# A change to a kernel

A Trainium2 kernel in Tile. Each change is traced through the code before it is run; then its result is given, and at the end why.

## The inputs

From the reference program:

~~~python
D_MODEL = 1024
BATCH = 1
SEQ = 1024
DEPTH = 2
GRID_W = 64
CTX_LEN = 256
N_FOURIER_GROUPS = 4
FOURIER_GROUP_DIM = D_MODEL // 8
FOURIER_WIDTH = N_FOURIER_GROUPS * FOURIER_GROUP_DIM
N_SGU_HEADS = 4
SGU_HEAD_DIM = D_MODEL // 8
SGU_WIDTH = N_SGU_HEADS * SGU_HEAD_DIM
CHUNK = 128
EVEN_IN_WIDTH = FOURIER_WIDTH + 2 * SGU_WIDTH
EVEN_OUT_WIDTH = FOURIER_WIDTH + SGU_WIDTH
NA_HEADS = 16
NA_HEAD_DIM = D_MODEL // NA_HEADS
WIN_H = 8
WIN_W = 16
D_FF = 2816
CONV_W = 3
N_MOD = 6
EPS = 1e-6
NEG_INF = -1e30
N_EVEN = (DEPTH + 1) // 2
N_ODD = DEPTH // 2
kernel_name = "hybrid_fourier_sgu_natten_dit"
_drawn_inputs = setup_inputs
def setup_inputs(seed: int = 0) -> dict:
    key = jax.random.key(seed)
    ks = jax.random.split(key, 24)
    nrm = jax.random.normal
    D = D_MODEL
    return {
        "x": nrm(ks[0], (BATCH, SEQ, D), jnp.float32),
        "c": nrm(ks[1], (BATCH, D), jnp.float32),
        "ctx": nrm(ks[2], (BATCH, CTX_LEN, D), jnp.float32),
        "c_ctx": nrm(ks[3], (D,), jnp.float32),
        "norm1_g": 1.0 + 0.1 * nrm(ks[4], (DEPTH, D), jnp.float32),
        "norm2_g": 1.0 + 0.1 * nrm(ks[5], (DEPTH, D), jnp.float32),
        "ada_w": 0.5 * D ** -0.5 * nrm(ks[6], (DEPTH, D, N_MOD * D), jnp.float32),
        "ada_b": 0.02 * nrm(ks[7], (DEPTH, N_MOD * D), jnp.float32),
        "even_w_in": D ** -0.5 * nrm(ks[8], (N_EVEN, D, EVEN_IN_WIDTH), jnp.float32),
        "even_w_s": CHUNK ** -0.5 * nrm(ks[9], (N_EVEN, N_SGU_HEADS, CHUNK, CHUNK), jnp.float32),
        "even_b_s": 1.0 + 0.1 * nrm(ks[10], (N_EVEN, N_SGU_HEADS, CHUNK), jnp.float32),
        "even_w_out": EVEN_OUT_WIDTH ** -0.5 * nrm(ks[11], (N_EVEN, EVEN_OUT_WIDTH, D), jnp.float32),
        "odd_w_qkv": D ** -0.5 * nrm(ks[12], (N_ODD, D, 3 * D), jnp.float32),
        "odd_q_g": 1.0 + 0.1 * nrm(ks[13], (N_ODD, NA_HEAD_DIM), jnp.float32),
        "odd_k_g": 1.0 + 0.1 * nrm(ks[14], (N_ODD, NA_HEAD_DIM), jnp.float32),
        "odd_rpb": 0.1 * nrm(ks[15], (N_ODD, NA_HEADS, 2 * WIN_H - 1, 2 * WIN_W - 1), jnp.float32),
        "odd_w_o": D ** -0.5 * nrm(ks[16], (N_ODD, D, D), jnp.float32),
        "ffn_w_up": D ** -0.5 * nrm(ks[17], (DEPTH, D, 2 * D_FF), jnp.float32),
        "ffn_conv_w": CONV_W ** -0.5 * nrm(ks[18], (DEPTH, CONV_W, D_FF), jnp.float32),
        "ffn_conv_b": 0.02 * nrm(ks[19], (DEPTH, D_FF), jnp.float32),
        "ffn_w_down": D_FF ** -0.5 * nrm(ks[20], (DEPTH, D_FF, D), jnp.float32),
    }
def setup_inputs(seed=0):
    import zlib
    import numpy as np
    out = dict(_drawn_inputs(seed))
    spreads = {}
    factors = {'ctx': 2.769,
     'even_b_s': 3.456,
     'odd_q_g': 8.0,
     'odd_k_g': 8.0,
     'odd_rpb': 29.066,
     'ffn_conv_b': 8.0}
    for name, (base, spread) in spreads.items():
        noise = np.random.default_rng([zlib.crc32(name.encode()), seed]).standard_normal(out[name].shape)
        drawn = base * np.exp(spread * noise) if base else spread * noise
        out[name] = __import__('jax').numpy.asarray(drawn.astype(out[name].dtype))
    for name, factor in factors.items():
        out[name] = (out[name] * factor).astype(out[name].dtype)
    return out
~~~

## The kernel

This version passes the check below. Parts that the changes do not touch are left out, as marked.

~~~python
import math
from contextlib import ExitStack
import concourse.bass as bass
import concourse.tile as tile
from concourse import mybir
from concourse.masks import make_identity
from concourse._compat import with_exitstack
F32 = mybir.dt.float32
F32R = mybir.dt.float32r
AF = mybir.ActivationFunctionType
ALU = mybir.AluOpType
PSUM = bass.MemoryType.PSUM
P = 128
D = 1024
KD = D // P
NL = 1024
NCX = 256
# ... lines 18 to 25 left out
ROWS = 16
CB = 8
PASSES = ((0, 0), (0, 1), (1, 0))
# ... lines 29 to 40 left out
class Squares:
    def __init__(self, net, pool):
        self.net, self.lasts, self.n = net, {}, 0
        self.acc = f32(net.t(pool, [P, 2, net.width // 2], "act", F32R, bufs=4)).rearrange("p a b -> p (a b)")
# ... lines 45 to 48 left out
    def add(self, k, b, x):
        self.n += 1
        self.lasts[b] = self.tmp[self.n % 2][:, :x.shape[1]]
        self.net.sq_add(k, self.cols(b), x, self.lasts[b])
    def get(self, b):
        return self.cols(b), self.lasts[b]
class Ffn:
# ... lines 56 to 67 left out
        self.net, self.nc, self.layer, self.xs, self.slabs, self.pool = net, net.nc, layer, xs, slabs, pool
        self.halves = HALVES[len(xs) - 1]
        self.w2 = net.width // 2
        self.acts, self.wds, self.raw, self.slots, self.hf = {}, {}, {}, {}, {}
# ... lines 72 to 74 left out
        self.sq = Squares(net, pool)
    def t(self, shape, tag, dtype=F32, bufs=None):
        return self.net.t(self.pool, shape, tag, dtype, bufs)
# ... lines 78 to 82 left out
        lo = i // 14 * h.step
        return self.slabs[i % 14][:, lo:lo + h.n]
    def begin(self):
# ... lines 86 to 89 left out
        first = {x: self.t([P, 2, 4, P], "wd", F32R, 4) for x in ("A00", "S1", "S4", "S2")}
# ... lines 91 to 96 left out
        self.first, self.busy = (self.up_weights(0, first), first), False
        for x in ("load0", "load1", "s", "A00", "S2", "S1", "S4", "A01", "S3"):
            self.first[0][x]()
    def scaled(self, s, i, k, o, r):
        nc, net = self.nc, self.net
        st, lo, n, c = self.halves[s].fresh[i]
# ... lines 103 to 105 left out
    def first_norm(self, i):
        st, lo, n, c = self.halves[0].fresh[i]
# ... lines 108 to 114 left out
        for i, (st, lo, n, c) in enumerate(self.halves[1].fresh):
# ... lines 116 to 126 left out
    def operands(self, s):
# ... lines 128 to 131 left out
        def split(op, j, x):
            net.split(self.part(s, op, j, 0), self.part(s, op, j, 1), x)
# ... lines 134 to 164 left out
    def up_weights(self, f, slots):
# ... lines 166 to 168 left out
        raw = {}
        def load(i):
            t = net.t(net.wpool, [P, KD, P], "wr", bufs=2)
            lo = i * DFF + f * P
            nc.sync.dma_start(t, up[:, lo:lo + P].rearrange("(k p) n -> p k n", p=P))
            raw[f"A{i}0"], raw[f"A{i}1"] = t[:, 0:4], t[:, 4:8]
# ... lines 175 to 177 left out
        def split(name):
            x = raw[name]
            net.split(slots[name][:, 0], slots[name][:, 1], x, nc.gpsimd if self.busy and name in self.POOL else None)
            if name == "A00":
                op(raw["A10"], x, raw["A10"], ALU.subtract)
                op(x, raw["S1"], x, ALU.subtract)
                raw["S3"], raw["S2"] = raw["A10"], x
            if name == "S1":
                op(x, raw["A01"], raw["S2"], ALU.subtract)
                raw["S4"] = x
# ... lines 188 to 190 left out
    def fetch(self, j):
        raw = self.t([P, 2, 512], "wrd")
        f, lo = j // 2 * 2, j % 2 * 512
        self.nc.sync.dma_start(raw, self.net.a["ffn_w_down"][self.layer][f * P:(f + 2) * P, lo:lo + 512]
                               .rearrange("(t p) n -> p t n", p=P))
        self.raw[j] = raw
    def down_weights(self, j):
        raw = self.raw.pop(j)
# ... lines 199 to 203 left out
    def up(self, s, f, hooks, downs, prep, beside):
# ... lines 205 to 227 left out
        cw, layer = net.convw[self.layer], self.layer
# ... lines 229 to 237 left out
        def add(o, x, y):
            nc.vector.tensor_tensor(o, x, y, ALU.add)
# ... lines 240 to 249 left out
        todo = [("P1", lambda: nc.scalar.activation(c00, x["P1"], AF.Copy)),
# ... lines 251 to 284 left out
    def down(self, s, j, d, blocks=None):
# ... lines 286 to 288 left out
        for lo, m in blocks or self.blocks(s):
            pd = net.t(net.ps, [P, 512], "pq")[:, :m]
            for i, f in enumerate(fs):
                for pi, (wp, sp) in enumerate(PASSES):
                    nc.tensor.matmul(pd, self.wds[j][i][:, wp, d % 4], self.acts[f][:, sp, lo:lo + m],
                                     start=(i == 0 and pi == 0), stop=(i == len(fs) - 1 and pi == 2))
            for st, t0, num, c in h.live:
                a, b = max(lo, c), min(lo + m, c + num)
                if a < b:
                    x = self.xs[st][d][:, t0 + a - c:t0 + b - c]
                    nc.vector.scalar_tensor_tensor(x, pd[:, a - lo:b - lo], net.mod[:, self.layer, st, 5, d:d + 1], x,
                                                   ALU.mult, ALU.add)
    def run(self, hooks, beside, early, done):
# ... lines 302 to 307 left out
        for s, norm in ((0, self.ahead()), (1, beside)):
            if s == 1:
                next(beside, None)
            for f in range(NF):
                self.up(s, f, hooks, [lambda d=d, j=f - 2: self.down(s, j, j % 2 * 4 + d) for d in range(4)]
                        if 2 <= f < NF - 1 else [], lambda: prep(f),
                        {i: lambda: next(norm, None) for i in self.BESIDE.get(f, ())})
                hooks = {}
            side = self.operands(1) if s == 0 else early()
            for d in range(4, KD):
                self.down(s, NF - 3, d)
                next(side, None)
            prep(NF)
            for b, block in enumerate(self.blocks(s) if s else [None]):
                for d in range(KD):
                    self.down(s, NF - 2 + d // 4, d, block and [block])
                    if s:
                        if d == 0:
                            for _ in side:
                                pass
                        done(d, b)
                    elif d % 3 == 0:
                        next(side, None)
            for _ in side:
                pass
class Net:
    def __init__(self, ctx, tc, a):
        self.ctx, self.tc, self.nc, self.a = ctx, tc, tc.nc, a
        self.uid = 0
    def nm(self, s):
        self.uid += 1
        return f"{s}_{self.uid}"
    def t(self, pool, shape, tag, dtype=F32, bufs=None):
        if bufs is None:
            bufs = self.psbufs.get(tag)
        kw = {} if bufs is None else {"bufs": bufs}
        return pool.tile(shape, dtype, tag=tag, name=self.nm(tag), **kw)
# ... lines 345 to 356 stand in the diff
        order = list(order)
        hooks = hooks or {}
        if by_block:
            for i, s in enumerate(srcs):
                some = [(w, outs[i:i + 1]) for w, outs in items if len(outs) > i]
                for it in [some] if not apart or i + 1 < len(srcs) else [[x] for x in some]:
                    self.proj(it, [s], order, hooks=hooks if i == 0 else None)
            return
        for ki, k in enumerate(order):
            for w, outs in items:
                for pi, (wp, sp) in enumerate(PASSES):
                    for s, o in zip(srcs, outs):
                        nc.tensor.matmul(o, w(wp, k), s(k, sp),
                                         start=(ki == 0 and pi == 0),
                                         stop=(ki == len(order) - 1 and pi == 2))
            if ki in hooks:
                hooks[ki]()
    def mm3(self, out, l, r, first=True, last=True):
        nc = self.nc
        for i, (a, b) in enumerate(PASSES):
            nc.tensor.matmul(out, l[a], r[b], start=(first and i == 0), stop=(last and i == 2))
    def columns(self, pool, name, parts):
# ... lines 379 to 381 left out
        for i, (ap, row, col) in enumerate(parts):
            (nc.sync if i % 2 == 0 else nc.scalar).dma_start(r[row:row + ap.shape[0], col:col + ap.shape[1]], ap)
            n = max(n, row + ap.shape[0])
        def rest():
            pt = self.t(self.ps, [P, 512], "pq")
            nc.tensor.transpose(pt[:, :n], r[:n, :], self.ident[:n, :n])
            c = self.t(self.cpool, [P, n], name)
            nc.vector.tensor_copy(c, pt[:, :n])
            return c
        return rest
    def setup(self, pool):
# ... lines 393 to 402 left out
        self.sT = self.t(self.apool, [P, KD, 32], "sT")
        nc.gpsimd.memset(self.sT, 0.0)
        self.ones = self.t(cp, [P, 1], "ones")
        nc.gpsimd.memset(self.ones, 1.0 / D)
        self.eps = self.t(cp, [P, 1], "eps")
        nc.gpsimd.memset(self.eps, EPS)
        self.mod = self.t(cp, [P, 2, 2, NMOD, KD], "mod")
        self.gs = self.t(cp, [P, 2, 2, 2, KD], "gs")
        def early():
            c = k1()
            nc.scalar.activation(self.sT[:, :, 0], c[:, 0:8], AF.Silu)
            nc.scalar.activation(self.sT[:, :, 1], c[:, 8:16], AF.Silu)
            self.n1g, self.n2g, self.convb = c[:, 16:32], c[:, 32:48], c[:, 48:92]
            self.adab = k2()
        def late():
            parts = [(a["ffn_conv_w"][0].rearrange("w (k p) -> (w k) p", p=P), 0, 0)]
            for i, g in enumerate(("odd_q_g", "odd_k_g")):
# ... lines 420 to 425 left out
            nc.vector.tensor_scalar(self.qg, c3[:, 66:67], -(HD ** -0.5), None, ALU.mult)
            blk = self.t(pool, [P, P], "rows", bufs=2)
            nc.gpsimd.memset(blk, 0.0)
            nc.gpsimd.memset(blk[0:HD, 0:HD], 1.0 / HD)
            nc.gpsimd.memset(blk[HD:P, HD:P], 1.0 / HD)
            self.blk = self.t(cp, [P, P], "blk", F32R)
            nc.vector.tensor_copy(self.blk, blk)
        return early, late
    def ada(self, layer, j, room):
# ... lines 435 to 444 stand in the diff
        nc.vector.tensor_copy(m, acc[:, 0:256])
        tr = self.t(self.ps, [P, 512], "pq")
        for b in range(2):
            nc.tensor.transpose(tr[:, b * P:(b + 1) * P], m[:, b * P:(b + 1) * P], self.ident)
        trv = tr[:, 0:256].rearrange("p (b q s) -> p s q b", b=2, q=4)
        bias = self.adab[:, layer * 48 + j * 8:layer * 48 + j * 8 + 8].rearrange("p (q b) -> p q b", b=2)
# ... lines 451 to 462 stand in the diff
        for i in range(n):
            nc.tensor.matmul(pm[:, i * P:(i + 1) * P], col[:, i:i + 1].broadcast_to([P, P]), self.ident,
                             start=True, stop=True)
        return pm[:, :n * P]
    def colsum(self, x):
        n = x.shape[1] // P
        pm = self.t(self.ps, [P, 512], "pq")
        for i in range(n):
            self.nc.tensor.matmul(pm[:, i:i + 1], x[:, i * P:(i + 1) * P], self.ones, start=True, stop=True)
        return pm[:, :n]
    def sq_add(self, k, acc, x, tmp):
        nc = self.nc
        nc.scalar.activation(acc if k == 0 else tmp, x, AF.Square)
        if 0 < k < KD - 1:
            nc.gpsimd.tensor_tensor(acc, acc, tmp, ALU.add)
    def presum(self, acc):
        pre = self.t(self.cpool, [P, 8], "pre", bufs=3)[:, :acc.shape[1] // P]
        self.nc.vector.tensor_copy(pre, self.colsum(acc))
        return pre
    def rstd_col(self, pre, last):
# ... lines 483 to 485 left out
        nc.vector.tensor_tensor(col, self.colsum(last), pre, ALU.add)
# ... lines 487 to 489 left out
    def spread_to(self, out, col):
        for i in range(0, col.shape[1], 4):
            n = min(4, col.shape[1] - i)
            pm = self.spread(col[:, i:i + n], n)
            self.nc.scalar.activation(out[:, i * P:i * P + pm.shape[1]], pm, AF.Copy)
    def finish(self, mats, srcs, order, update, ffn, acc, square):
        queue, cols, left = [], {}, []
        seq = (0, 2, 1) if len(srcs) == 3 else (0, 1)
        for b in seq:
            for e, w, outs in mats:
                self.proj([(w, [outs[b]])], [srcs[b]], order, hooks=queue.pop(0) if queue else None)
# ... lines 501 to 503 left out
            def sums(b=b):
                with self.tc.high_priority():
                    a, last = acc(b)
                    cols[b] = self.rstd_col(self.presum(a), last)
            def rest(b=b):
                with self.tc.high_priority():
                    self.spread_to(acc(b)[0], cols[b])
                ffn.first_norm(b // 2)
                if b == seq[-2]:
                    left.append(ffn.operands(0))
                    for _ in range(4):
                        next(left[0])
# ... lines 516 to 521 left out
    def norm_block(self, xs, r, hs, layer, n, s, scratch, pool=False):
# ... lines 523 to 545 left out
        for st, x, lo, n, c, ho in ((0, xl, 0, 512, 0, self.lat), (0, xl, 512, 512, 512, self.lat + 512),
                                    (1, xc, 0, NCX, NL, 0)):
# ... lines 548 to 552 left out
        tag, bufs = ("hs", 14) if i < 7 else ("hx", 2)
        return [self.t(self.hpool, [P, self.width], tag, F32R, bufs=bufs) for _ in range(2)]
    def xl(self):
# ... lines 556 to 558 left out
    def srcs(self, h, ctx):
        cols = [slice(self.lat + lo, self.lat + lo + 512) for lo in (0, 512)] + [slice(0, NCX)] * ctx
        return [lambda k, p, c=c: h[k][p][:, c] for c in cols]
    def even(self, h, ada, spill, ws, hooks, close):
# ... lines 563 to 565 left out
        srcs = self.srcs(h, True)
# ... lines 567 to 585 left out
        first = go(8, 9, ws=ws, hooks=hooks)
        ws = [self.weights(w_in[:, 10 * P:11 * P])]
        spill()
        with tc.tile_pool(name="sgu", bufs=1) as pool:
            def gelu_v(g, pl, pc):
# ... lines 591 to 593 left out
                def rest():
                    tl = self.t(self.ps, [P, NL], "ps")
                    tcx = self.t(self.ps, [P, 512], "pq")
                    for i in range(10):
                        o = tl[:, i * P:(i + 1) * P] if i < 8 else tcx[:, (i - 8) * P:(i - 7) * P]
                        nc.tensor.transpose(o, vt[:, i * P:(i + 1) * P], self.ident)
                    vl, vc = self.xl(), self.xc()
                    nc.scalar.activation(vl, tl, AF.Copy)
                    nc.vector.tensor_copy(vc, tcx[:, 0:NCX])
                    sq = self.t(pool, [P, NL + NCX], "vt", bufs=2)
                    nc.scalar.activation(sq[:, 0:NL], tl, AF.Square)
                    nc.scalar.activation(sq[:, NL:], tcx[:, 0:NCX], AF.Square)
                    nc.vector.tensor_reduce(ss[:, g, :], sq.rearrange("p (n c) -> p n c", c=P),
                                            mybir.AxisListType.X, ALU.add)
                    v.append((vl, vc))
# ... lines 609 to 615 left out
            def spatial():
                r3()
                for g in range(G):
                    raw = self.t(pool, [P, P], "ut", bufs=2)
# ... lines 620 to 691 left out
    def tables(self, pool):
        nc, a = self.nc, self.a
        def load(name, n, k):
            x = self.t(pool, [P, 2, k, n], name, F32R)
            nc.gpsimd.dma_start(x, a[name].rearrange("q (k p) n -> p q k n", p=P))
            return [[x[:, q, i] for q in range(2)] for i in range(k)]
# ... lines 698 to 704 left out
    def fourier(self, fl, fc, tables, pool):
# ... lines 706 to 710 left out
        streams = [(fl, NL, pl, tabs, altr, altc[:, 0:2], pm[:, 0:P], pm[:, 256:258]),
# ... lines 712 to 718 left out
        for f, L, ps, *_ in streams:
            half = L // 2
# ... lines 721 to 732 left out
        for (f, L, ps, tb, ar, ac, mid, _), es, e in zip(streams, eo, em):
            half = L // 2
# ... lines 735 to 749 left out
        for (f, L, ps, tb, ar, ac, _, end), st, ms in zip(streams, sts, mss):
            half = L // 2
            nt = half // P
            for i in range(2):
                for lt in range(nt):
                    self.mm3(ps[:, i], [st[i][:, q, lt * P:(lt + 1) * P] for q in range(2)],
                             [tb[lt][q][:, i * half:(i + 1) * half] for q in range(2)],
                             first=(lt == 0), last=(lt == nt - 1 and i == 1))
# ... lines 758 to 772 left out
    def headnorm(self, pk, n, g, pool):
        nc = self.nc
        sp = self.t(pool, [P, 2, n], f"hsp{n}", F32R, bufs=1)
# ... lines 776 to 779 left out
        def rest():
            pm = self.t(self.ps, [P, 512], "pq")[:, :n]
            for q in range(2):
                nc.tensor.matmul(pm, self.blk, sp[:, q], start=(q == 0), stop=(q == 1))
            nc.scalar.activation(r, pm, AF.Sqrt, bias=self.eps)
            nc.vector.reciprocal(r, r)
            nc.vector.scalar_tensor_tensor(r, pk, g, r, ALU.mult, ALU.mult)
            return r
# ... lines 788 to 798 left out
    def qkv(self, h, pool, ready, begun):
# ... lines 800 to 819 left out
        def vv(pr, pl, pc):
# ... lines 821 to 824 left out
            def rest():
                o = self.t(pool, [P, 2 * (NL + NCX)], "kvs", F32R, bufs=2)
                ts = [self.t(self.ps, [P, 512], tag) for tag in ("pq", "pq", "pq")]
                for i in range(10):
                    nc.tensor.transpose(ts[i // 4][:, i % 4 * P:(i % 4 + 1) * P], vt[:, i * P:(i + 1) * P], self.ident)
                for x, i0, nt in ((ts[0], 0, 4), (ts[1], 4, 4), (ts[2][:, 0:NCX], 8, 2)):
                    src = x.rearrange("p (i e c) -> p e i c", i=nt, e=2)
                    dst = [o.rearrange("p (e i q c) -> p e i q c", e=2, i=10, q=2)[:, :, i0:i0 + nt, q]
                           for q in range(2)]
                    nc.scalar.activation(dst[0], src, AF.Copy)
                    nc.vector.tensor_tensor(dst[1], src, f32(dst[0]), ALU.subtract)
                nc.sync.dma_start(self.vd[2 * pr:2 * pr + 2].rearrange("e p n -> p e n"),
                                  f32(o).rearrange("p (e n) -> p e n", e=2))
# ... lines 838 to 843 left out
        todo = []
        for pr in range(NPAIR):
            items, outs = [], []
            pc = None
            for which in range(3):
# ... lines 849 to 863 left out
                srcs = self.srcs(h, True)
# ... lines 865 to 871 left out
                todo = []
                for wh, pl, px in outs:
                    todo += qk(pr, wh, pl, px) if wh < 2 else vv(pr, pl, px)
                items, outs = [], []
            ready(pr)
        for f in todo:
            f()
    def bias_setup(self, pool):
# ... lines 880 to 882 left out
        for c0 in range(0, 8, 2):
            e = self.t(pool, [HEADS, 2, 31, 24], "rpe", bufs=1)
            nc.gpsimd.memset(e, 0.0)
            for c in range(2):
                nc.gpsimd.tensor_scalar(e[:, c, 8:23, :], r[:, :, 7 - c0 - c:31 - c0 - c], -1.0, None, ALU.mult)
# ... lines 888 to 890 left out
            yield
# ... lines 892 to 899 left out
    def att_load(self, hd):
        nc = self.nc
        pr, e = hd // 2, hd % 2
# ... lines 903 to 908 left out
        raw = self.t(self.att0, [P, ROWS, 3, 8], "braw")
        nc.sync.dma_start(raw.rearrange("p r k c -> p (r k c)"), self.bd[hd].rearrange("r c x -> (r c) x"))
# ... lines 911 to 914 left out
        for i in range(2):
            nc.sync.dma_start(f32(k[i * HD:(i + 1) * HD]), self.kd[pr, i, sl])
            nc.sync.dma_start(f32(q[i * HD:(i + 1) * HD]), self.qd[pr, 0, sl])
        nc.sync.dma_start(f32(ql), self.qd[pr, 1, sl])
        nc.sync.dma_start(f32(v).rearrange("p i s c -> p (i s c)"), self.vd[hd])
        b = self.bias[e]
        rk = raw.rearrange("p r k c -> p k r c")
        mi = self.mi.rearrange("p (k r c) -> p k r c", k=3, c=8)
        mr = self.mr.rearrange("p (r c) -> p r c", c=8).unsqueeze(1).broadcast_to([P, 2, ROWS, 8])
        for lo, n, k0, m in ((896, 2, 1, mr), (0, 3, 0, mi), (640, 2, 0, mr)):
# ... lines 925 to 931 stand in the diff
        oo, of, todo, wide, scaled, done, first_scores = [], [], [], [], [], [], []
        def keys(cb):
            loc = list(range(max(cb - 1, 0), min(cb + 2, CB)))
            return [8, 9] + loc if cb == CB - 1 else loc + [8, 9]
        def slots(cb):
            u = cb % 2
            ks = [cb + 1, cb - 1, cb] if u else [cb - 1, cb, cb + 1]
            return [k for k in ks if 0 <= k < CB] + [8, 9]
        def scores(hd, cb):
            if cb == 2 and hd + 1 < HEADS:
                tiles[hd + 1] = self.att_load(hd + 1)
            q, ql, k, v, b = tiles[hd]
            ks = keys(cb)
            s = self.t(self.ps, [P, NL], "st")
            c = slice(cb * P, (cb + 1) * P)
            if cb == CB - 1:
                runs = [(0, 8, 2), (256, cb - 1, 2)]
# ... lines 949 to 956 left out
            st[hd, cb] = s[:, runs[0][0]:runs[1][0] + runs[1][2] * P], b
            if cb % 2 == 0:
                first_scores[:] = [s]
        def biasmax(hd, cb):
            s, b = st[hd, cb]
            bo = 896 if cb == 0 else 384 if cb == CB - 1 else 0
            n = s.shape[1]
            t = self.t(pool, [P, 640], "t", bufs=4)
            m = self.t(pool, [P, 1], "m", bufs=4)
            nc.vector.tensor_tensor_reduce(out=t[:, :n], in0=s, in1=b[:, bo:bo + n], scale=1.0, scalar=3.0e38,
                                           op0=ALU.add, op1=ALU.min, accum_out=m)
            st[hd, cb] = t[:, :n], m
# ... lines 969 to 975 stand in the diff
            t, _ = st[hd, cb]
            j, u = cb // 2, cb % 2
            if u == 0:
                ph[hd, j] = self.t(pool, [P, 2, 5, 2, P], "ph", F32R, bufs=2), self.t(self.ps, [P, 512], "tx")
            tl, tx = self.t(self.ps, [P, 512], "tl"), ph[hd, j][1]
            for i, kt in enumerate(slots(cb)):
                src = t[:, keys(cb).index(kt) * P:(keys(cb).index(kt) + 1) * P]
                o = tl[:, i * P:(i + 1) * P] if kt < 8 else tx[:, (2 * (kt - 8) + u) * P:(2 * (kt - 8) + u + 1) * P]
                nc.tensor.transpose(o, src, self.ident)
            n = len(slots(cb)) - 2
            st[hd, cb] = tl[:, :n * P].rearrange("p (k q) -> p k q", q=P), ph[hd, j][0][:, :, 3 - n:3, u]
        def high(hd, cb):
            tl, v = st[hd, cb]
            nc.scalar.activation(v[:, 0], tl, AF.Copy)
        def low(hd, cb):
            tl, v = st.pop((hd, cb))
# ... lines 992 to 1001 left out
        def values(hd, j):
            p = ph.pop((hd, j))[0]
# ... lines 1004 to 1006 left out
            one = [(kt, u) for u, kt in ((0, 2 * j - 1), (1, 2 * j + 2)) if 0 <= kt < CB]
            for n, (kt, i) in enumerate(both[:3]):
                nc.tensor.matmul(po, v[:, kt], p[:, 0, i], start=(n == 0), stop=False)
            for kt, u in one:
# ... lines 1011 to 1016 left out
            st[hd, j, "o"] = po
        def upper(hd, j):
            po = st[hd, j, "o"]
            lo = self.t(pool, [P, 256], "low", bufs=1)
            nc.scalar.activation(lo[HD:P], po[HD:P], AF.Copy)
            st[hd, j, "o"] = po, lo
        def four(ap):
            return ap.rearrange("p (u r c) -> p u r c", u=2, c=8)
        def chunk(t, j):
            return t.rearrange("p (r cb c) -> p cb r c", cb=CB, c=8)[:, 2 * j:2 * j + 2]
        def add(hd, j):
            po, lo = st.pop((hd, j, "o"))
            pr, e = hd // 2, hd % 2
            if e == 0 and j == 0:
                oo.append(self.operand(pr))
                of.append(self.t(self.wpool, [P, NL], "wr", bufs=2))
            nc.vector.tensor_tensor(chunk(of[pr], j)[e * HD:(e + 1) * HD], four(po[0:HD]), four(lo[HD:P]), ALU.add)
            if e == 1:
                rc = self.t(pool, [P, 2, 2], "rc", bufs=4)
                nc.vector.reciprocal(rc, sums[pr][:, 2 * j:2 * j + 2])
                todo.append((pr, j, rc))
        def widen():
            pr, j, rc = todo.pop(0)
# ... lines 1040 to 1042 left out
            wide.append((pr, j, rb))
        def spread(s):
            pr, j, rb = wide.pop()
            for u in range(2):
                nc.tensor.transpose(s[:, 768 + u * P:768 + (u + 1) * P], rb[:, u], self.ident)
            scaled.append((pr, j, s))
        def scale():
            pr, j, s = scaled.pop()
            o = chunk(of[pr], j)
            nc.vector.tensor_tensor(o, o, four(s[:, 768:1024]), ALU.mult)
            done.append((pr, j))
        def split():
            pr, j = done.pop()
            o, h, l = (chunk(t[:, 0:NL], j) for t in (of[pr], oo[pr][0], oo[pr][1]))
            nc.scalar.activation(h, o, AF.Copy)
            nc.gpsimd.tensor_tensor(l, o, f32(h), ALU.subtract)
        order = (('S0', 0), ('w1', 3), ('H0', 1), ('L1', 4), ('R0', 0), ('F0', 2), ('T1', 1), ('E0', 1), ('F1', 2), ('A1', 4), ('T0', 0), ('c0', 2), ('S1', 0), ('X1', 2), ('V1', 3), ('M0', 0), ('w0', 2), ('c1', 2), ('E1', 1), ('Y1', 2))
        unit = dict(S=scores, T=biasmax, E=expo, F=flip, c=high, w=low)
        pair = dict(X=highx, Y=lowx, V=values, L=upper, A=add)
# ... lines 1062 to 1075 stand in the diff
                    elif f[0] == "H":
                        if done:
                            split()
                    elif 0 <= i - lag < n:
                        hd, j = pairs[i - lag]
                        if f[0] in unit:
# ... lines 1082 to 1093 stand in the diff
        dr = tc.dram_tile
        xd = dr([KD, P, NL + NCX], F32, name="xd")
        self.kd = dr([NPAIR, 2, P, NL + NCX], F32, name="kd")
        self.vd = dr([HEADS, P, 20 * HD], F32, name="vd")
        self.qd = dr([NPAIR, 2, P, NL], F32, name="qd")
        self.nd = [dr([KD, P, w // 2], F32, name=f"nd{i}") for i, w in enumerate(WIDTH)]
        self.bd = dr([HEADS, ROWS, 8, 384], F32, name="bd")
        T = NL + NCX
        pool = tc.tile_pool
        self.psbufs = {"ps": 2, "pq": 4}
        self.cpool = self.ctx.enter_context(pool(name="cpool", bufs=1))
        self.wpool = self.ctx.enter_context(pool(name="wpool", bufs=2))
        with tc.using_default_side("right"):
            self.xpool = self.ctx.enter_context(pool(name="xpool", bufs=8))
# ... lines 1108 to 1114 left out
        with tc.using_default_side("right"):
            self.apool = astack.enter_context(pool(name="ada", bufs=1))
        mstack = ExitStack()
        mp = mstack.enter_context(pool(name="mix", bufs=1))
        with pool(name="psa", bufs=2, space=PSUM) as self.ps:
            xl, xc = [self.xl() for _ in range(KD)], [self.xc() for _ in range(KD)]
            sstack = ExitStack()
            sp = sstack.enter_context(pool(name="start", bufs=1))
            early, late = self.setup(mp)
            def load(src, pool, tag, q, bufs=None):
                t = self.t(pool, [P, D], tag, bufs=bufs)
                q.dma_start(t, src)
                return t
            xn = [[load(a["x"][0, i * P:(i + 1) * P, :], self.hpool, "hs", (nc.scalar, nc.sync)[i % 2], 14)
                   for i in range(4)]]
            early()
            acc = self.t(sp, [P, T], "acc")
            h = [self.operand(i) for i in range(KD)]
            blks = self.blocks(xl, xc, h)
            def turn(i, k):
                n = len(xn[i])
                pt = self.t(self.ps, [P, 512], "pq")
                for j in range(n):
                    nc.tensor.transpose(pt[:, j * P:(j + 1) * P], xn[i][j][:, k * P:(k + 1) * P], self.ident)
                if i == 0:
                    nc.vector.tensor_copy(blks[i][2][k], pt[:, :n * P])
                else:
                    nc.scalar.activation(blks[i][2][k], pt[:, :n * P], AF.Copy)
            def rms(i):
                n = len(xn[i])
                ss = self.t(sp, [P, 4], "ssx", bufs=3)[:, :n]
                for j in range(n):
                    junk = self.t(sp, [P, D], "junk", bufs=1)
                    nc.scalar.activation(junk, xn[i][j], AF.Square, accum_out=ss[:, j:j + 1])
                nc.scalar.activation(ss, ss, AF.Sqrt, bias=self.eps, scale=1.0 / D)
                nc.vector.reciprocal(ss, ss)
                nc.scalar.activation(acc[:, blks[i][0]], self.spread(ss, n), AF.Copy)
            def norm(i):
# ... lines 1153 to 1159 stand in the diff
                turn(0, k)
            rms(0)
            for g in (first, self.ada(0, 0, room)):
# ... lines 1163 to 1170 stand in the diff
                    turn(i, k)
                rms(i)
                norm(i)
            hooks = {2: lambda: rest_of(1), 5: lambda: rest_of(2)}
            def spill():
                sstack.close()
                for k in range(KD):
                    nc.sync.dma_start(xd[k, :, 0:NL], xl[k])
# ... lines 1179 to 1186 stand in the diff
            order = (4, 5, 6, 7, 0, 1, 2, 3)
            def operand(k, src):
                y[k] = self.operand(order.index(k))
                for x, lo, n in ((src[0], self.lat, NL), (src[1], 0, NCX)):
                    self.split(y[k][0][:, lo:lo + n], y[k][1][:, lo:lo + n], x)
            for k, src in [(4 + g, b[g]) for g in range(4)] + [(g, f[g]) for g in range(3)]:
                operand(k, src)
            xl, xc, items = [], [], []
            fstack = ExitStack()
            hooks = {1: lambda: next(work), 4: lambda: (next(work), operand(3, f[3]))}
            for d in range(KD):
                x1, x2 = self.xl(), self.xc()
# ... lines 1199 to 1201 left out
                pc = self.t(self.ps, [P, 512], "pq")
                items.append((d, self.weights(a["even_w_out"][0][:, d * P:(d + 1) * P]),
                              [pl[:, 0:512], pl[:, 512:1024], pc[:, 0:NCX]]))
                xl.append(x1)
                xc.append(x2)
                if d == KD - 2:
                    continue
                blks = self.blocks(xl, xc, None)
                def update(e, i, out):
                    c, st, xs, _ = blks[i]
                    nc.vector.scalar_tensor_tensor(xs[e], out, self.mod[:, 0, st, 2, e:e + 1], xs[e],
                                                   ALU.mult, ALU.add)
                if d == KD - 1:
                    for _ in more:
# ... lines 1216 to 1218 left out
                    hooks = self.finish(items, self.srcs(y, True), order, update, ffn, sq.get,
                                        lambda e, i: sq.add(e, i, blks[i][2][e]))
                    break
                self.proj([it[1:] for it in items], self.srcs(y, True), order=order, hooks=hooks)
                if d == 0:
                    fp = fstack.enter_context(pool(name="ffn0", bufs=1))
                    more = rest(chunks[6:], lambda: self.t(fp, [P, D], "wd", bufs=4))
                    hooks = {i: lambda: next(more, None) for i in range(KD)}
                    ffn = Ffn(self, 0, (xl, xc), [t for k in order[:7] for t in y[k]], fp)
                    sq = ffn.sq
                for e, w, outs in items:
                    for i in range(3):
                        update(e, i, outs[i])
                        sq.add(e, i, blks[i][2][e])
                items = []
        self.psbufs = {"pq": 8}
        with pool(name="psb", bufs=2, space=PSUM) as self.ps:
            h = [[ffn.slabs[2 * k + q] for q in range(2)] for k in range(KD - 1)]
            wide, cols = [], []
            def scratch():
                return self.t(fp, [P, 8 * P], "wq", bufs=3)
            def beside():
                e = f32(ffn.act()).rearrange("p a b -> p (a b)")
                acc, tmp = e[:, 0:512], e[:, 512:1024]
# ... lines 1243 to 1247 left out
            def early():
                h.append(self.operand(KD - 1))
                r = self.t(fp, [P, 4, P], "ws", bufs=1).rearrange("p k n -> p (k n)")
                self.spread_to(r, cols[0])
                yield
                with tc.issue_after(ffn.tail.ins):
                    self.norm_block([x[:, 0:508] for x in xl], r[:, 0:508],
                                    [[p[:, NCX:NCX + 508] for p in hk] for hk in h], 1, 0, 0, scratch)
                yield
                wide.extend(f32(ffn.act()).rearrange("p a b -> p (a b)") for _ in range(2))
            late = ([((xl, 448, 384),), ((xl, 768, 256), (xc, 0, NCX))],
                    [((xl, 0, 508, 324, 60),), ((xl, 0, 832, 192, 64), (xc, 1, 0, NCX, 256))])
            def done(d, b):
                o, c = room(d, b), 0
# ... lines 1262 to 1264 left out
                if 0 < d < KD - 1:
                    nc.gpsimd.tensor_tensor(room(0, b), room(0, b), o, ALU.add)
            def room(d, b):
                n = 384 + 128 * b
                if d == 0 or (d == KD - 1 and b == 0):
                    lo = 384 * b if d == 0 else 896
                    return wide[0][:, lo:lo + n]
                return wide[1][:, d % 2 * 648:d % 2 * 648 + n]
            def sums(b):
                cols.append(self.rstd_col(self.presum(room(0, b)), room(KD - 1, b)))
            def norm(b):
                self.spread_to(room(0, b), cols[b + 1])
                for x, st, t0, n, c in late[1][b]:
                    ho = t0 if st else NCX + t0
                    self.norm_block([t[:, t0:t0 + n] for t in x], room(0, b)[:, c:c + n],
                                    [[p[:, ho:ho + n] for p in hk] for hk in h], 1, 0, st, scratch, b == 1)
            ffn.run(hooks, beside(), early, done)
            begun = []
            for b in range(2):
                sums(b)
                begun.append(self.qkv_begin(h, b))
# ... lines 1286 to 1288 left out
            att = ExitStack()
            with tc.using_default_side("right"):
                self.att_begin(att.enter_context(pool(name="att0", bufs=1)))
            first = []
            def ready(pr):
                if pr == 1:
                    first.append(self.att_load(0))
            with pool(name="qkv", bufs=1) as kp:
                self.qkv(h, kp, ready, begun)
        cstack.close()
# ... lines 1299 to 1309 stand in the diff
            def update(e, i, out):
# ... lines 1311 to 1317 stand in the diff
                    continue
                if d == KD - 1:
                    ffn.begin()
                    hooks = self.finish(items, self.srcs(o, False), range(KD), update, ffn, sq.get,
                                        lambda e, i: sq.add(e, i, blks[i][2][e]))
                    break
                self.proj([items[0][1:]], self.srcs(o, False))
                for i in range(2):
                    update(d, i, outs[i])
                    sq.add(d, i, blks[i][2][d])
                items = []
            def emit(d, lo, n):
                m = n // P
                ot = self.t(fp, [P, 8, P], "ot", bufs=2)
                for i0 in range(0, m, 4):
                    i1 = min(i0 + 4, m)
                    pt = self.t(self.ps, [P, 512], "pq")
                    for i in range(i0, i1):
                        nc.tensor.transpose(pt[:, (i - i0) * P:(i - i0 + 1) * P],
                                            xl[d][:, lo + i * P:lo + (i + 1) * P], self.ident)
# ... lines 1338 to 1344 left out
            def early():
                for d in range(KD):
                    emit(d, 0, 384)
                    yield
            def done(d, b):
# ... lines 1350 to 1353 left out
            ffn.run(hooks, iter(()), early, done)
@with_exitstack
def hybrid_backbone_kernel(ctx: ExitStack, tc: tile.TileContext, args, out):
    Net(ctx, tc, args).run(out)
def _constants():
# ... lines 1359 to 1364 left out
    ph = 2 * np.pi * np.outer(c, c) / P
# ... lines 1366 to 1391 left out
def kernel(**inputs):
# ... lines 1393 to 1403 left out
    for i, (shape, dtype) in enumerate(_OUTS):
        dt = _mybir.dt.from_np(_np.dtype(dtype))
        outs.append(nc.dram_tensor(f"out_{i}_dram", shape, dt, kind="ExternalOutput").ap())
# ... lines 1407 to 1410 left out
~~~

## The check

Each version is built for the chip and then run in the instruction-level simulator with its race detector on. The run must end, and the outputs must be finite and agree with the reference within bounds. A version can fail by a data race, a semaphore race, a deadlock, NaN or inf, wrong values, a read of memory that it has not written, or a refusal by the build. The simulator fills memory that was never written with NaN and refuses most reads of bytes that still belong to an earlier tile. Tile gives a tile its slot at its first write; tiles of one tag take their slots in the order in which the code first writes them, while other ready work may be reordered; a deadlock over slots is found when the kernel is built. The race detector takes semaphore waits and drains, with what follows from them, as order. Queue order serves between TensorE's matmuls and transposes, except in the row-tile case below; on another engine it does not order a compute instruction's write after an earlier compute instruction's read, whatever the distance. It also counts as data races, when nothing orders them, two engines on one PSUM bank and 32-partition quadrant, reads included; two matmuls from different row tiles of one tiling mode into one bank and quadrant; and two Pool instructions in which different Q7 cores both read or both write the same 16 partitions, the cores being counted from each operand's start partition. A wait on an engine's compute instruction covers its earlier compute instructions. Most reads of SBUF or PSUM bytes last written under another tensor's name are refused, padding included.

## Change 1, to the kernel above

~~~diff
--- before.py
+++ after.py
@@ -345,12 +345,14 @@
     def split(self, h, l, src, e=None):
         self.nc.scalar.activation(h, src, AF.Copy)
         return (e or self.nc.vector).tensor_tensor(l, src, f32(h), ALU.subtract)
-    def weights(self, src):
-        nc = self.nc
-        raw = self.t(self.wpool, [P, KD, P], "wr", bufs=2)
-        nc.sync.dma_start(raw, src.rearrange("(k p) n -> p k n", p=P))
+    def raw_weights(self, src, tag="wr"):
+        raw = self.t(self.wpool, [P, KD, P], tag, bufs=2)
+        self.nc.sync.dma_start(raw, src.rearrange("(k p) n -> p k n", p=P))
+        return raw
+    def weights(self, src, raw=None, e=None):
+        raw = self.raw_weights(src) if raw is None else raw
         w = self.t(self.wpool, [P, 2, KD, P], "wh", F32R, bufs=2)
-        self.split(w[:, 0], w[:, 1], raw)
+        self.split(w[:, 0], w[:, 1], raw, e)
         return lambda part, k: w[:, part, k, :]
     def proj(self, items, srcs, order=range(KD), by_block=False, hooks=None, apart=False):
         nc = self.nc
@@ -435,10 +437,13 @@
         nc, a = self.nc, self.a
         acc = self.t(self.ps, [P, 512], "pq")
         for k in range(KD):
-            w = room()
-            nc.sync.dma_start(w, a["ada_w"][layer, k * P:(k + 1) * P, j * D:(j + 1) * D])
+            w = [room() for _ in range(2)]
+            for i in range(2):
+                lo = j * D + i * 512
+                self.loaded = nc.sync.dma_start(w[i], a["ada_w"][layer, k * P:(k + 1) * P, lo:lo + 512])
             for q in range(4):
-                nc.tensor.matmul(acc[32 * q:32 * q + 32, 0:256], self.sT[:, k, :], w[:, 256 * q:256 * q + 256],
+                nc.tensor.matmul(acc[32 * q:32 * q + 32, 0:256], self.sT[:, k, :],
+                                 w[q // 2][:, 256 * (q % 2):256 * (q % 2) + 256],
                                  start=(k == 0), stop=(k == KD - 1), tile_position=(0, 32 * q))
             yield
         m = room()[:, 0:256]
@@ -451,12 +456,40 @@
         for s in range(2):
             nc.vector.tensor_tensor(self.mod[:, layer, s, j, :].rearrange("p (q b) -> p q b", b=2),
                                     trv[:, s], bias, ALU.add)
+        self.gains(layer, j, (0, 1))
+    def gains(self, layer, j, streams):
+        nc = self.nc
         if j in (1, 4):
             n = 0 if j == 1 else 1
             g = (self.n1g if n == 0 else self.n2g)[:, layer * 8:layer * 8 + 8]
-            for s in range(2):
+            for s in streams:
                 nc.vector.scalar_tensor_tensor(self.gs[:, layer, n, s, :], self.mod[:, layer, s, j, :], 1.0, g,
                                                ALU.add, ALU.mult)
+    def ada_sums(self, layer, j, room):
+        nc, a = self.nc, self.a
+        acc = room()
+        for half in range(2):
+            x = acc[:, half * 512:half * 512 + 512]
+            lo = j * D + half * 512
+            for k in range(0, KD, 2):
+                w = room().rearrange("p (t n) -> p t n", t=2)
+                nc.sync.dma_start(w, a["ada_w"][layer, k * P:(k + 2) * P, lo:lo + 512].rearrange("(t p) n -> p t n", p=P))
+                for i in range(2):
+                    c = self.sT[:, k + i, 0:1]
+                    if k + i == 0:
+                        nc.vector.tensor_scalar(x, w[:, i], c, None, ALU.mult)
+                    else:
+                        nc.vector.scalar_tensor_tensor(x, w[:, i], c, x, ALU.mult, ALU.add)
+                yield
+        def rest():
+            tr = self.t(self.ps, [P, 512], "pq")
+            for e in range(KD):
+                nc.tensor.matmul(tr[:, e:e + 1], acc[:, e * P:(e + 1) * P], self.ones, start=True, stop=True)
+            b = layer * 48 + j * 8
+            nc.vector.scalar_tensor_tensor(self.mod[:, layer, 0, j, :], tr[:, 0:KD], float(D),
+                                           self.adab[:, b:b + 8], ALU.mult, ALU.add)
+            self.gains(layer, j, (0,))
+        return rest
     def spread(self, col, n):
         nc = self.nc
         pm = self.t(self.ps, [P, 512], "pq")
@@ -925,7 +958,7 @@
             nc.gpsimd.tensor_tensor(b[:, lo:lo + n * P].rearrange("p (k r c) -> p k r c", k=n, c=8),
                                     rk[:, k0:k0 + n], m, ALU.add)
         return q, ql, k, v, b
-    def attention(self, pool, first):
+    def attention(self, pool, first, xl):
         nc = self.nc
         self.att1 = pool
         tiles, st, ph, sums = {0: first}, {}, {}, {}
@@ -969,7 +1002,7 @@
         def expo(hd, cb):
             t, m = st[hd, cb]
             pr, e = hd // 2, hd % 2
-            if e == 0 and cb == 0:
+            if e == 0 and cb == 0 and pr > 0:
                 sums[pr] = self.t(pool, [P, CB, 2], "sums", bufs=2)
             nc.scalar.activation(t, t, AF.Exp, bias=m, scale=-1.0, accum_out=sums[pr][:, cb, e:e + 1])
         def flip(hd, cb):
@@ -1062,14 +1095,24 @@
         pairs = [(hd, j) for hd in range(HEADS) for j in range(CB // 2)]
         n = len(pairs)
         engines = mybir.EngineType
+        proj = []
+        sums[0] = self.t(pool, [P, CB, 2], "sums", bufs=2)
+        def project(k):
+            if k == 0:
+                proj.append(self.t(self.ps, [P, NL], "st"))
+            w, out = proj
+            for pi, (wp, sp) in enumerate(PASSES):
+                for i, src in enumerate(self.srcs(oo, False)):
+                    nc.tensor.matmul(out[:, i * 512:(i + 1) * 512], w(wp, k), src(k, sp),
+                                     start=(k == 0 and pi == 0), stop=(k == KD - 1 and pi == 2))
         with self.tc.manual_schedule(engines={engines.PE, engines.DVE, engines.Activation}):
             for i in range(n + max(lag for _, lag in order)):
-                if i % 2 == 1 and todo and not wide:
+                if (i % 2 == 1 or i >= n) and todo and not wide:
                     widen()
                 for f, lag in order:
                     if f[0] == "R":
-                        if i < n and wide and i % 2 == 0:
-                            spread(first_scores[0])
+                        if wide and (i >= n or i % 2 == 0):
+                            spread(first_scores[0] if i < n else self.t(self.ps, [P, NL], "st"))
                     elif f[0] == "M":
                         if scaled:
                             scale()
@@ -1082,12 +1125,27 @@
                             unit[f[0]](hd, 2 * j + int(f[1]))
                         else:
                             pair[f[0]](hd, j)
-            while todo or wide:
+                if i == n - 12:
+                    raw = self.raw_weights(self.a["odd_w_o"][0][:, 0:P], "wh")
+                if i == n - 1:
+                    proj.append(self.weights(None, raw, nc.gpsimd))
+                if i == n:
+                    project(0)
+                elif i > n:
+                    project(2 * (i - n) - 1)
+                    if i < n + 4:
+                        project(2 * (i - n))
+            while done or todo or wide:
+                if done:
+                    split()
+                    continue
                 if not wide:
                     widen()
                 spread(self.t(self.ps, [P, NL], "st"))
                 scale()
                 split()
+            project(KD - 1)
+            nc.vector.scalar_tensor_tensor(xl[0], proj[1], self.mod[:, 1, 0, 2, 0:1], xl[0], ALU.mult, ALU.add)
         return oo
     def run(self, out):
         nc, tc, a = self.nc, self.tc, self.a
@@ -1153,7 +1211,7 @@
                 c, st, xs, hs = blks[i]
                 self.norm_block(xs, acc[:, c], hs, 0, 0, st, lambda: self.t(sp, [P, 512], "nt", bufs=4))
             def room():
-                return self.t(mp, [P, D], "adaw", bufs=3)
+                return self.t(mp, [P, 512], "adaw", bufs=6)
             first = self.ada(0, 1, room)
             for k in range(KD):
                 next(first)
@@ -1163,8 +1221,9 @@
                 for _ in g:
                     pass
             w = [self.weights(a["even_w_in"][0][:, g * P:(g + 1) * P]) for g in (8, 9)]
-            for lo, n, src in ((0, 4, a["x"][0, 512:]), (4, 2, a["ctx"][0])):
-                xn.append([load(src[i * P:(i + 1) * P], sp, f"xn{lo + i}", nc.sync) for i in range(n)])
+            with tc.issue_after(self.loaded.ins):
+                for lo, n, src in ((0, 4, a["x"][0, 512:]), (4, 2, a["ctx"][0])):
+                    xn.append([load(src[i * P:(i + 1) * P], sp, f"xn{lo + i}", nc.sync) for i in range(n)])
             norm(0)
             def rest_of(i):
                 for k in range(KD):
@@ -1179,8 +1238,24 @@
                     nc.sync.dma_start(xd[k, :, NL:], xc[k])
                 late()
             def rest(chunks, room):
+                left = []
                 for layer, j in chunks:
-                    yield from self.ada(layer, j, room)
+                    if layer == 0 or j < 2:
+                        yield from self.ada(layer, j, room)
+                    else:
+                        one = self.ada_sums(layer, j, room)
+                        for i in range(KD):
+                            next(one)
+                            if i == 3:
+                                while left:
+                                    left.pop()()
+                            yield
+                        try:
+                            next(one)
+                        except StopIteration as e:
+                            left.append(e.value)
+                for fn in left:
+                    fn()
             chunks = [(0, j) for j in (2, 3, 4, 5)] + [(1, j) for j in (1, 0, 2, 3, 4, 5)]
             f, b, work = self.even(h, rest(chunks[:6], room), spill, w, hooks, mstack.close)
             y = {}
@@ -1299,11 +1374,11 @@
         self.psbufs = {"st": 2, "tl": 2, "tx": 1, "po": 1}
         self.hpool = self.ctx.enter_context(pool(name="hpool1", bufs=1))
         self.width, self.lat = WIDTH[0], 0
-        with pool(name="att", bufs=1) as ap, pool(name="psc", bufs=2, space=PSUM) as self.ps:
-            o = self.attention(ap, first[0])
+        with pool(name="att", bufs=1, reuse_waits="tile") as ap, pool(name="psc", bufs=2, space=PSUM, reuse_waits="tile") as self.ps:
+            o = self.attention(ap, first[0], xl)
         att.close()
         self.psbufs = {"pq": 8}
-        with pool(name="psd", bufs=2, space=PSUM) as self.ps, pool(name="ffn1", bufs=1) as fp:
+        with pool(name="psd", bufs=2, space=PSUM, reuse_waits="tile") as self.ps, pool(name="ffn1", bufs=1) as fp:
             ffn = Ffn(self, 1, (xl,), [t for k in range(KD - 1) for t in o[k]], fp)
             sq = ffn.sq
             blks = self.blocks(xl, None, None)
@@ -1311,7 +1386,9 @@
                 xs = blks[i][2]
                 nc.vector.scalar_tensor_tensor(xs[e], out, self.mod[:, 1, 0, 2, e:e + 1], xs[e], ALU.mult, ALU.add)
             items = []
-            for d in range(KD):
+            for i in range(2):
+                sq.add(0, i, blks[i][2][0])
+            for d in range(1, KD):
                 outs = [self.t(self.ps, [P, 512], "pq") for _ in range(2)]
                 items.append((d, self.weights(a["odd_w_o"][0][:, d * P:(d + 1) * P]), outs))
                 if d == KD - 2:
~~~

### Trace

1. Hunks in diff order.
 - `raw_weights`/`weights`: the load is separated, takes a tag, and the low half may run on an engine `e`. Tags "wr" and "wh", 2 slots each.
 - `ada`: each 1024-column load becomes two of 512, and `self.loaded` keeps the last one. `gains` is factored out.
 - `ada_sums`: new, a vector-engine sum over k with a PE column sum, for stream 0 only.
 - `attention`: takes `xl`; `sums[0]` is created early; `project` and the first output projection are added ("st" PSUM, "wh" SBUF), and the tail drain now also empties `done`.
 - `run`: "adaw" becomes 6 x [P,512]; `issue_after` covers the `xn` loads; `rest` chooses `ada` or `ada_sums`; pools get `reuse_waits="tile"`; the layer-1 loop starts at d = 1.

2. `ada` halves. For q = 0, 1 the operand is `w[0]` at columns 0 and 256; for q = 2, 3 it is `w[1]` at 0 and 256. Half i is loaded from `j*D + i*512`, so q reads columns 256q to 256q+255 as before. `m = room()[:, 0:256]` fits in 512. Space: 6 x 2 KiB equals 3 x 4 KiB. Two tiles per k from six slots are freed by that k's matmuls.

3. Could the narrow `room` reach `ada_sums`, which rearranges a 1024-wide tile? `chunks[:6]` is (0,2),(0,3),(0,4),(0,5),(1,1),(1,0), all meeting `layer == 0 or j < 2`. `chunks[6:]` is (1,2) to (1,5), with the room `self.t(fp, [P, D], "wd", bufs=4)`. The widths match.

4. `ada_sums` arithmetic. For half 0, k = 0, 2, 4, 6, `w[:, i]` holds rows (k+i)*128+p, multiplied by `sT[:, k+i, 0:1]`. The first trip writes x with `tensor_scalar`; seven later ones accumulate, so x is initialised. Half 1 repeats on columns 512 to 1023. Then tr[m, e] is the sum over p of acc[p, 128e+m] / 1024, and the factor `float(D)` restores it. Old layout: column 256q+128b+p goes to index 2q+b, the same index e. The bias slice is `layer*48 + j*8`, as before. One PSUM input, one SBUF tensor: legal. The eight one-column matmuls with start=True clear only written bits, not data, by the Trainium skill's page on PSUM, so earlier columns survive.

5. Generator counts. `ada_sums` yields 2 x 4 = 8 times; `rest` calls `next(one)` eight times, and the ninth raises StopIteration carrying `rest`, which is caught. Four chunks give 32 yields. Hooks at d = 1 to 5 give 40 calls, so call 33 runs the last `left`. Every layer-1 value exists well before attention.

6. Do four "wd" slots deadlock with acc held? Within a chunk, acc holds one slot and three serve w. In the next chunk, acc1 stays until i == 3, acc2 takes another, and two remain; each w is freed by its two DVE instructions. This needs allocation from free slots rather than strict rotation. The first `ada(0, 1, room)` already holds a "pq" accumulator while eight `turn(0, k)` tiles pass through four slots. Likely closed. The `tr` tile replaces `ada`'s own accumulator and transpose tiles, so "pq" pressure does not rise.

7. Does anything read layer 1, stream 1 of mod 2..5? The layer-1 update uses `mod[:, 1, 0, 2, ...]`; `Ffn(self, 1, (xl,), ...)` has only xl, and `down` uses `st` from its halves. The context norm in layer 1 is n = 0, needing j = 0, 1, which still take the two-stream `ada`. Closed by the printed callers.

8. `issue_after(self.loaded.ins)`: `loaded` is the last load of `ada(0, 0)`, exhausted before the block. The xn loads write their own tags in `sp`, and nothing that load needs waits for xn. No cycle.

9. Attention tail, n = 16 x 4 = 64, largest lag 4, so i runs to 67. Pair 6 adds its e = 1 pieces at i = 56 to 59. Widen at 57, 59, 61, 63; spread at 58, 60, 62, 64. Piece j = 3 is scaled at 64 and split by H0 at 65. Pair 7 adds at 64 to 67. Widen, spread and scale run at 65 (j0), 66 (j1), 67 (j2); splits of j0 and j1 at 66 and 67. After the loop `done` holds (7,2) and `todo` holds (7,3). The while loop first splits (7,2), then widens, spreads, scales and splits (7,3). All pieces are finished.

10. Does `project` read an operand too early? i = 64: k = 0. i = 65: 1, 2. i = 66: 3, 4. i = 67: 5, 6. `oo[6]` was completed at i = 65's H0. `project(7)` comes after the drain. The set is 0..7 once each; start is set only at k = 0, pi = 0 and stop at k = 7, pi = 2. The halves are separate 512-column banks, so neither start clears the other.

11. Do "st" slots (2) lock up? At 63, S0 and S1 fill x and y. T0 (lag 0) frees x at 63. At i = 64, R0 takes a fresh tile in x while S1's tile is still unread; T1 (lag 1) then reads y; M0 reads x. `project(0)`, at the end of i = 64, takes y, and T1 stands earlier on DVE. At 65, 66 and 67 each spread takes x, freed by the previous iteration's `scale`. No DVE instruction ahead of the freeing one needs the later PE write. The drain's single spread also uses x. No cycle.

12. Only columns 768 to 1023 of each fresh spread tile are written, and `scale` reads `s[:, 768:1024]` exactly. No unwritten PSUM is read.

13. "wh" slots: raw (4 KiB) is loaded at i = 52, w (8 KiB) is written at i = 63, filling two slots with the qkv weights finished. "wr" is avoided because `of` holds both its slots. Afterwards, d = 1 loads into "wr" after `of` is released, and its "wh" takes raw's slot. `proj` is then `[w, out]`, as `w, out = proj` expects. The Pool subtraction uses SBUF operands only, so the Trainium skill's bar on GpSimd in PSUM does not touch it.

14. `sums[0]` is only named early; its first write is `expo(0, 0)`. With `pr > 0` the others are created as before.

15. Final update: `proj[1]` [P,1024] in PSUM times a scalar plus xl[0] in SBUF, one PSUM tensor. Then `sq.add(0, i, ...)` for two blocks initialises the accumulators (k = 0 writes acc directly) before d = 1 adds. The loop over 1..7 keeps the paired 6 and 7 for `finish`. d = 0 is neither doubled nor lost.

16. `reuse_waits="tile"`: could it drop an order between psc and psd, or att and ffn1? The name suggests waits per old tile instead of per pool; the defining lines are not printed. Nothing printed shows a missing wait.

17. Weighing: the riskiest new access is the projection's accumulator in one of two "st" slots during the drain, closed by T1 preceding `project(0)` and each `scale` preceding the next spread; next comes `oo[6]`, closed by the H0 split at i = 65. What remains is the unseen pool option. The forecast is that the version should pass.

Verdict before the run: it passes the check (chance of passing: 83 in 100).

### Result

The version passed the check.

## Why change 1 passed

A near version read memory that it had not written, or went out of bounds:

~~~text
RuntimeError: Attempt to read data for sbuf tensor hx_2890_19931 (id: 1611) accessed memory that's potentially conflicting with
  - hs_478_2925 (line 344, id: 380)
~~~

From that version to this one:

~~~diff
--- before.py
+++ after.py
@@ -1136,5 +1136,8 @@
                     if i < n + 4:
                         project(2 * (i - n))
-            while todo or wide:
+            while done or todo or wide:
+                if done:
+                    split()
+                    continue
                 if not wide:
                     widen()
~~~

After the main loop ends at i = 67, `done` holds piece (7, 2): it was scaled by `M0` in that trip, after `H0` had split (7, 1). `todo` holds (7, 3), added by `A1`. `while done or todo or wide` with `if done: split()` splits (7, 2) first, then takes (7, 3) through widen, spread, scale and split. Both halves of the eighth operand are complete before `project(KD - 1)`.

Without those lines, the loop goes straight to (7, 3), and `split()` runs `done.pop()`, which takes the newest entry, (7, 3). The loop ends with (7, 2) never split, so its chunk of `oo[7]` stays unwritten. The eighth operand has tag "hx", since `i < 7` selects "hs". The message names an hx tensor read over bytes of hs_478. The reader is likely an output-projection matmul; the message names no instruction.

The deciding rule comes from the check and the message: most reads of bytes last written under another tensor's name are refused, and this one was.

The old loop was safe with `while todo or wide`. Its `R0` needed `i < n` and an even i, so the last scale in the loop was at i = 62 and `H0` split it at 63. The change lets `R0` run at every i from 64 on, which leaves one entry in `done`.

On a chip. No chip run of this version is shown, and a pass in the simulator leaves that open.

The trace in hindsight. The forecast was right. Step 9 decided it: it found `done` holding (7,2) and `todo` holding (7,3) after i = 67, and recounting the order table gives the same. Step 10 adds that `oo[6]` is split at 65, two trips before `project(6)` at 67.

Step 17 named the "st" slots and `oo[6]` as riskiest rather than the leftover piece, though step 9 had closed that. Step 16 rested on the option `reuse_waits="tile"`, whose defining lines are not printed; the pass settles it for this program in the simulator only. Step 6 inferred the slot rule from existing code, and the pass agrees that no build deadlock arises.

To carry over. When a change makes a software-pipelined loop run more stages in its tail, list what each queue holds after the last trip, and check that the drain empties every one, including a queue popped from its newest end.
